# A change to a kernel

A Trainium2 kernel in Tile for eight cores. Each change is traced through the code before it is run; then its result is given, and at the end why.

## The inputs

From the reference program:

~~~python
D_MODEL = 1024
BATCH = 1
SEQ = 512
DEPTH = 2
CTX_LEN = 256
GRID_W = 64
ROPE_THETA = 10000.0
RMS_EPS = 1e-6
QBLK = 128
NEG_INF = -1e30
N_BRANCH = 3
MLA_HEADS = 8
MLA_NOPE = 64
MLA_ROPE = 32
MLA_V = 64
MLA_Q_RANK = 384
MLA_KV_RANK = 256
MLA_WIDTH = MLA_HEADS * MLA_V
MLA_SCALE = (MLA_NOPE + MLA_ROPE) ** -0.5
SWA_HEADS = 8
SWA_KV_HEADS = 2
SWA_GROUP = SWA_HEADS // SWA_KV_HEADS
SWA_HEAD_DIM = 64
SWA_WIDTH = SWA_HEADS * SWA_HEAD_DIM
SWA_KV_WIDTH = SWA_KV_HEADS * SWA_HEAD_DIM
WINDOW = 128
SWA_BAND = QBLK + 2 * WINDOW
SWA_SCALE = SWA_HEAD_DIM ** -0.5
AX_HEADS = 8
AX_KV_HEADS = 2
AX_GROUP = AX_HEADS // AX_KV_HEADS
AX_HEAD_DIM = 64
AX_WIDTH = AX_HEADS * AX_HEAD_DIM
AX_KV_WIDTH = AX_KV_HEADS * AX_HEAD_DIM
AX_SCALE = AX_HEAD_DIM ** -0.5
KV_SPLITS = (MLA_KV_RANK, MLA_ROPE, SWA_KV_WIDTH, SWA_KV_WIDTH, AX_KV_WIDTH, AX_KV_WIDTH)
Q_SPLITS = (MLA_Q_RANK, SWA_WIDTH, AX_WIDTH, MLA_WIDTH, SWA_WIDTH, AX_WIDTH, N_BRANCH * D_MODEL)
def setup_float32(seed: int = 0) -> dict:
    key = jax.random.key(0)
    ks = jax.random.split(key, 20)
    D = D_MODEL
    f32 = jnp.float32
    def nrm(k, shape, scale):
        return jax.random.normal(k, shape, f32) * scale
    return {
        'x': nrm(ks[0], (BATCH, SEQ, D), 1.0),
        'c': nrm(ks[1], (BATCH, D), 1.0),
        'ctx': nrm(ks[2], (BATCH, CTX_LEN, D), 1.0),
        'c_ctx': nrm(ks[3], (D,), 1.0),
        'ada_w': nrm(ks[4], (DEPTH, D, 3 * D), 0.5 * D ** -0.5),
        'ada_b': nrm(ks[5], (DEPTH, 3 * D), 0.02),
        'norm_w': 1.0 + nrm(ks[6], (DEPTH, D), 0.1),
        'w_in': nrm(ks[7], (DEPTH, D, IN_WIDTH), D ** -0.5),
        'mla_q_norm': 1.0 + nrm(ks[8], (DEPTH, MLA_Q_RANK), 0.1),
        'mla_w_uq': nrm(ks[9], (DEPTH, MLA_Q_RANK, MLA_HEADS * (MLA_NOPE + MLA_ROPE)), MLA_Q_RANK ** -0.5),
        'mla_kv_norm': 1.0 + nrm(ks[10], (DEPTH, MLA_KV_RANK), 0.1),
        'mla_w_ukv': nrm(ks[11], (DEPTH, MLA_KV_RANK, MLA_HEADS * (MLA_NOPE + MLA_V)), MLA_KV_RANK ** -0.5),
        'swa_sink': nrm(ks[12], (DEPTH, SWA_HEADS), 0.5),
        'ax_q_norm': 1.0 + nrm(ks[13], (DEPTH, AX_HEAD_DIM), 0.1),
        'ax_k_norm': 1.0 + nrm(ks[14], (DEPTH, AX_HEAD_DIM), 0.1),
        'w_o_mla': nrm(ks[15], (DEPTH, MLA_WIDTH, D), MLA_WIDTH ** -0.5),
        'w_o_swa': nrm(ks[16], (DEPTH, SWA_WIDTH, D), SWA_WIDTH ** -0.5),
        'w_o_ax': nrm(ks[17], (DEPTH, AX_WIDTH, D), AX_WIDTH ** -0.5),
        'w_out': nrm(ks[18], (DEPTH, D, D), D ** -0.5),
        'final_norm_w': 1.0 + nrm(ks[19], (D,), 0.1),
    }
def setup_float32(seed=0):
    import zlib
    import numpy as np
    out = dict(_drawn_inputs(seed))
    spreads = {}
    factors = {'ctx': 4.329,
     'ada_b': 7.68,
     'norm_w': 6.974,
     'mla_q_norm': 8.0,
     'mla_w_uq': 4.461,
     'mla_kv_norm': 8.0,
     'swa_sink': 8.0,
     'ax_q_norm': 8.0,
     'ax_k_norm': 8.0}
    for name, (base, spread) in spreads.items():
        noise = np.random.default_rng([zlib.crc32(name.encode()), seed]).standard_normal(out[name].shape)
        drawn = base * np.exp(spread * noise) if base else spread * noise
        out[name] = jnp.asarray(drawn.astype(out[name].dtype))
    for name, factor in factors.items():
        out[name] = (out[name] * factor).astype(out[name].dtype)
    return out
def setup_inputs():
    return {k: jnp.asarray(v).astype(jnp.bfloat16) for k, v in setup_float32(0).items()}
~~~

## The kernel

This version passes the check below. Parts that the changes do not touch are left out, as marked.

~~~python
import numpy as np
from concourse import mybir
import concourse.bass as bass
F32 = mybir.dt.float32
F16 = mybir.dt.float16
BF = mybir.dt.bfloat16
F32R = mybir.dt.float32r
AF = mybir.ActivationFunctionType
OP = mybir.AluOpType
AX = mybir.AxisListType
RG = [list(range(8))]
EPS = 1e-6
MLA_SCALE = 96 ** -0.5
def input_shard_spec():
    return {"ada_w": (None, None, ("core_a", "core_b", "hbm"))}
def _rope_cols(t, valid):
    row, col = t // 64, t % 64
    def tab(d):
        f = 10000.0 ** (-np.arange(0, d, 2, dtype=np.float32) / np.float32(d))
        f = f.astype(np.float32)
        ar = row[:, None].astype(np.float32) * f
        ac = col[:, None].astype(np.float32) * f
        cos = np.concatenate([np.cos(ar), np.cos(ar), np.cos(ac), np.cos(ac)], 1)
        sin = np.concatenate([-np.sin(ar), np.sin(ar), -np.sin(ac), np.sin(ac)], 1)
        cos = np.where(valid[:, None], cos, 1.0)
        sin = np.where(valid[:, None], sin, 0.0)
        return cos, sin
    c64, s64 = tab(32)
    c32, s32 = tab(16)
    return np.concatenate([c64, s64, c32, s32], 1).astype(np.float32)
def _tables():
    own = np.zeros((8, 96, 192), np.float32)
    for r in range(8):
        loc = np.arange(96)
        t = 128 * (loc % 6) + 16 * r + loc // 6
        valid = t < 512
        own[r] = _rope_cols(np.where(valid, t, 0), valid)
    tt = np.arange(512)
    qt = _rope_cols(tt, tt < 512).reshape(4, 128, 192).transpose(1, 0, 2).copy()
    import ml_dtypes
    i = np.arange(128)
    ident = np.eye(128, dtype=np.float32)
    low = np.where(i[None, :] < i[:, None], -1e30, 0.0).astype(np.float32)
    up = np.where(i[None, :] > i[:, None], -1e30, 0.0).astype(np.float32)
    cb = np.concatenate([ident, low, up], 1).astype(ml_dtypes.bfloat16)
    return own, qt, cb, ident.astype(np.float16), ident
def kernel(tc, ins, outs):
    nc = tc.nc
    V, S, P, G = nc.vector, nc.scalar, nc.tensor, nc.gpsimd
    pid = nc.sync.partition_id()
    own_np, qt_np, cb_np, i16_np, i32_np = _tables()
    own_d = nc.inline_tensor(own_np, name="rope_own")
    qt_d = nc.inline_tensor(qt_np, name="rope_q")
    cb_d = nc.inline_tensor(cb_np, name="const_bf")
    i16_d = nc.inline_tensor(i16_np, name="const_id16")
    i32_d = nc.inline_tensor(i32_np, name="const_id32")
    import contextlib
    es = contextlib.ExitStack()
    with es:
        sb = es.enter_context(tc.sbuf_pool(name="sb", bufs=1))
        tmp = es.enter_context(tc.sbuf_pool(name="tmp", bufs=2))
        ppA = es.enter_context(tc.psum_pool(name="ppA", bufs=2))
        ppZ = es.enter_context(tc.psum_pool(name="ppZ", bufs=2))
        ppB = es.enter_context(tc.psum_pool(name="ppB", bufs=2))
        def psA(shape=(128, 512), dt=F32):
            return ppA.tile(list(shape), dt, tag="a", name="pa")
        def psZ(shape, dt=F32):
            return ppZ.tile(list(shape), dt, tag="z", name="pz")
        def psB(shape=(128, 2, 512), dt=F32):
            return ppB.tile(list(shape), dt, tag="b", name="pb")
        def mm(out, lhsT, rhs, start, stop):
            P.matmul(out, lhsT, rhs, start=start, stop=stop, skip_group_check=True)
        def dma(out, in_):
            nc.sync.dma_start(out=out, in_=in_)
        def adma(out, in_):
            nc.scalar.dma_start(out=out, in_=in_)
        ET = mybir.EngineType
        es.enter_context(tc.manual_schedule(engines={ET.DVE, ET.SP, ET.PE}))
        vecc = sb.tile([16, 128], BF, name="vecc")
        vec = sb.tile([64, 128], BF, name="vec")
        cb = sb.tile([128, 384], BF, name="cb")
        identb, mlow, mup = cb[:, 0:128], cb[:, 128:256], cb[:, 256:384]
        ada = [sb.tile([128, 8, 384], BF, name="ada0", tag="ada"), None]
        xs = sb.tile([96, 1024], BF, name="xs", tag="xs")
        xv = ins["x"][0].rearrange("(q r p) d -> r q p d", q=4, r=8, p=16)
        cv = ins["ctx"][0].rearrange("(q r p) d -> r q p d", q=2, r=8, p=16)
        id16 = sb.tile([128, 128], F16, name="id16")
        adw0 = ins["ada_w"][0].rearrange("(k p) c -> p k c", p=128)
        dma(ada[0][:, 0:4], adw0[:, 0:4])
        adma(vecc[0:8], ins["c"][0].rearrange("(j p) -> j p", p=128))
        adma(vecc[8:16], ins["c_ctx"].rearrange("(j p) -> j p", p=128))
        adma(cb[:], cb_d[:, :])
        pidA = nc.scalar.partition_id()
        for q in range(4):
            (adma if q < 2 else dma)(xs[16 * q:16 * q + 16], xv[bass.ds(pidA if q < 2 else pid, 1), q].rearrange("o p d -> (o p) d"))
        for q in range(2):
            (adma if q < 1 else dma)(xs[64 + 16 * q:80 + 16 * q], cv[bass.ds(pidA if q < 1 else pid, 1), q].rearrange("o p d -> (o p) d"))
        dma(ada[0][:, 4:8], adw0[:, 4:8])
        dma(vec[0:48], ins["ada_b"].rearrange("l (j p) -> (l j) p", p=128))
        dma(vec[48:64], ins["norm_w"].rearrange("l (j p) -> (l j) p", p=128))
        W = {}
        def gate(dst, src):
            V.tensor_copy(dst, src)
        def load_tok(l, ks, g=None):
            if ks[0] == 0:
                W["tok"] = sb.tile([128, 8, 1184], BF, name="wtok", tag="wtok")
            wv = ins["w_in"][l].rearrange("(k p) c -> p k c", p=128)
            for k in ks:
                if g is not None:
                    gate(W["tok"][0:1, k, 0:1], g)
                dma(W["tok"][:, k:k + 2, :], wv[:, k:k + 2, 0:1184])
        def load_cols(l, key, width, parts, g=None):
            if key not in W or W[key][0] != l:
                W[key] = (l, sb.tile([128, 8, width], BF, name="w" + key))
            t = W[key][1]
            wv = ins["w_in"][l].rearrange("(k p) c -> p k c", p=128)
            for o, c0, wd in parts:
                if g is not None:
                    gate(t[0:1, 0, o:o + 1], g)
                dma(t[:, :, o:o + wd], wv[:, :, bass.ds(pid * wd + c0, wd)])
        QP = ((0, 1184, 64), (64, 1696, 64))
        ZP = ((128, 2208, 64), (192, 2720, 64), (256, 3232, 64))
        GP = ((0, 3744, 128), (128, 4768, 128), (256, 5792, 128))
        def load_small(l):
            W["uq"] = sb.tile([128, 3, 96], BF, name="wuq")
            dma(W["uq"][:], ins["mla_w_uq"][l].rearrange("(k p) c -> p k c", p=128)[:, :, bass.ds(pid * 96, 96)])
            W["ukv"] = sb.tile([128, 2, 128], BF, name="wukv")
            dma(W["ukv"][:], ins["mla_w_ukv"][l].rearrange("(k p) c -> p k c", p=128)[:, :, bass.ds(pid * 128, 128)])
            W["sink"] = sb.tile([128, 1], BF, name="wsink")
            dma(W["sink"][:], ins["swa_sink"][l:l + 1, bass.ds(pid, 1)].partition_broadcast(128).rearrange("p o c -> p (o c)"))
        def load_norms(l):
            W["na"] = sb.tile([128, 128], BF, name="wna")
            dma(W["na"][:, 0:64], ins["ax_q_norm"][l:l + 1, :].partition_broadcast(128).rearrange("p o c -> p (o c)"))
            dma(W["na"][:, 64:128], ins["ax_k_norm"][l:l + 1, :].partition_broadcast(128).rearrange("p o c -> p (o c)"))
            W["nc"] = sb.tile([96, 640], BF, name="wnc")
            dma(W["nc"][:, 0:384], ins["mla_q_norm"][l:l + 1, :].partition_broadcast(96).rearrange("p o c -> p (o c)"))
            dma(W["nc"][:, 384:640], ins["mla_kv_norm"][l:l + 1, :].partition_broadcast(96).rearrange("p o c -> p (o c)"))
        def load_o(l):
            W["o"] = sb.tile([128, 3, 4, 1024], BF, name="wo", tag="wo")
            G.tensor_copy(W["o"][64:65, 2, 0, 0:1], kB["m"][64:65, 0, 0:1])
            for b, nm in ((2, "w_o_ax"), (1, "w_o_swa"), (0, "w_o_mla")):
                dma(W["o"][:, b], ins[nm][l].rearrange("(k p) c -> p k c", p=128))
        def load_out(l):
            W["out"] = sb.tile([128, 8, 1024], BF, name="wout", tag="wout")
            wv = ins["w_out"][l].rearrange("(k p) c -> p k c", p=128)
            for k in range(0, 8, 4):
                dma(W["out"][:, k:k + 4, :], wv[:, k:k + 4, :])
        load_tok(0, (0, 2))
        qtab = sb.tile([128, 4, 192], F32, name="qtab")
        qtab = sb.tile([128, 4, 192], F32, name="qtab")
        rown = sb.tile([96, 192], F32, name="rown")
        eps = sb.tile([128, 1], F32, name="eps")
        G.memset(eps[:], EPS)
        ones_r = sb.tile([128, 128], F32R, name="ones_r")
        G.memset(ones_r[:].bitcast(F32), 1.0)
        vx = {}
        for b in "msa":
            vx[b] = sb.tile([128, 6, 65], F16, name="vx" + b)
            G.memset(vx[b][:, :, 64:65], 2.0)
        kB = {}
        for b, kk in (("m", 96), ("s", 64), ("a", 64)):
            kB[b] = sb.tile([kk + 1, 8, 96], F16, name="kBx" + b)
            G.memset(kB[b][kk:kk + 1], 1.0)
        dumm = sb.tile([128, 1], F32, name="dumm")
        S.activation(dumm[:], eps[:], AF.Tanh)
        def warm(n):
            pw = psZ((128, 384))
            for _ in range(n):
                mm(pw[:], identb, cb[:], True, True)
        def table(fn, src):
            S.activation(dumm[0:src.shape[0]], src, fn, scale=0.0, bias=eps[0:src.shape[0]])
        pv = psA((128, 16), BF)
        P.transpose(pv[:], vecc[:, :], identb[0:16, 0:16])
        vc = sb.tile([128, 16], F32, name="vc")
        V.tensor_copy(vc[:], pv[:])
        th = tmp.tile([128, 16], F32, name="th")
        S.activation(th[:], vc[:], AF.Tanh, scale=0.5)
        table(AF.Sqrt, th[:, 0:1])
        sc2 = tmp.tile([128, 16], F32, name="sc2")
        V.scalar_tensor_tensor(sc2[:], th[:], 1.0, vc[:], OP.add, OP.mult)
        V.tensor_scalar_mul(sc2[:], sc2[:], 0.5)
        cs = sb.tile([128, 8, 4], F16, name="cs")
        scv = sc2[:].rearrange("p (t j) -> p j t", t=2)
        V.tensor_copy(cs[:, :, 0:2], scv)
        V.tensor_tensor(cs[:, :, 2:4], scv, cs[:, :, 0:2], OP.subtract)
        vt = sb.tile([128, 64], F32, name="vt")
        def mods(l):
            pm = psA((128, 3, 4))
            for i in range(3):
                for k in range(8):
                    mm(pm[:, i, :], ada[l][:, k, 128 * i:128 * i + 128], cs[:, k, :], k == 0, k == 7)
            mlo = tmp.tile([128, 3, 2], F32, name="mlo")
            V.tensor_copy(mlo[:], pm[:, :, 2:4])
            msrc = sb.tile([128, 3, 2], F32, name=f"msrc{l}")
            V.tensor_tensor(msrc[:], pm[:, :, 0:2], mlo[:], OP.add)
            mall = sb.tile([128, 8, 6], F32, name=f"mall{l}")
            return msrc, (mall[:], msrc[:].rearrange("p a b -> p (a b)"), "repeat", "R p f -> S p R f", {})
        def mods_end(l, item):
            mv = item[0].rearrange("p r (i g) -> p (r i) g", g=2)
            bias = vt[:, 24 * l:24 + 24 * l]
            nw = vt[:, 48 + 8 * l:56 + 8 * l]
            M = sb.tile([128, 24, 2], F32, name=f"M{l}")
            V.tensor_tensor(M[:], mv, bias.unsqueeze(2).to_broadcast([128, 24, 2]), OP.add)
            V.scalar_tensor_tensor(M[:, 8:16, :], M[:, 8:16, :], 1.0, nw.unsqueeze(2).to_broadcast([128, 8, 2]), OP.add, OP.mult)
            V.tensor_scalar_mul(M[:, 16:24, :], M[:, 16:24, :], 0.5)
            ME = sb.tile([128, 24, 6], F32, name=f"ME{l}")
            V.tensor_copy(ME[:, :, 0:4], M[:, :, 0:1].to_broadcast([128, 24, 4]))
            V.tensor_copy(ME[:, :, 4:6], M[:, :, 1:2].to_broadcast([128, 24, 2]))
            return ME
        def xchg(*groups):
            outs_ = [it[0] for g in groups for it in g]
            with tc.collective(replica_groups=RG, shared_outs=outs_, sems=len(groups)) as cc:
                incs = []
                for sem, items in zip(cc.sems, groups):
                    incs.append(0)
                    for dst, src, kind, pat, sizes in items:
                        incs[-1] += cc.remote_dma_broadcast_einops(dst, src, remote_sem=sem, sizes=sizes, **{kind: pat})
                for sem, inc, items in zip(cc.sems, incs, groups):
                    cc.wait_inc(sem, inc, acquire=[it[0] for it in items])
        xT0 = []
        for hf in range(2):
            px = psA((128, 4, 96), BF)
            for j in range(4):
                P.transpose(px[:, j, :], xs[:, 512 * hf + 128 * j:512 * hf + 128 * j + 128], identb[0:96, 0:96])
            xt_ = sb.tile([128, 4, 96], F32, name=f"xT0{hf}", tag=f"xT0{hf}")
            V.tensor_copy(xt_[:].rearrange("d j (p q) -> d j q p", q=6), px[:].rearrange("d j (q p) -> d j q p", q=6))
            xT0.append(xt_)
        M = [None, None]
        cosq = sb.tile([128, 6, 2, 64], F32, name="cosq")
        sinq = sb.tile([128, 4, 2, 64], F32, name="sinq")
        kc = sb.tile([96, 4, 64], F32, name="kc")
        ks_ = sb.tile([96, 4, 64], F32, name="ks")
        rqm = qtab[:, :, 128:192]
        def swp(ap):
            return ap.rearrange("p (a s d) -> p a s d", a=2, s=2)
        def tables(l):
            na = W["na"]
            wk = na[0:96, 64:128]
            if l == 0:
                V.tensor_copy(kc[:, 0:2], rown[:, 0:64].unsqueeze(1).to_broadcast([96, 2, 64]))
                V.tensor_copy(ks_[:, 0:2], rown[:, 64:128].unsqueeze(1).to_broadcast([96, 2, 64]))
            V.tensor_tensor(kc[:, 2, :], rown[:, 0:64], wk, OP.mult)
            for s in range(2):
                V.tensor_tensor(swp(ks_[:, 2, :])[:, :, s], swp(rown[:, 64:128])[:, :, s], swp(wk)[:, :, 1 - s], OP.mult)
            V.tensor_copy(kc[:, 3, :], kc[:, 2, :])
            V.tensor_copy(ks_[:, 3, :], ks_[:, 2, :])
# ... lines 247 to 250 left out
                V.tensor_copy(sinq[:, :, 0], qtab[:, :, 64:128])
                G.memset(cosq[:, 4:6, 0], 1.0)
                V.tensor_copy(cosq[:, 4:6, 1], wq.unsqueeze(1).to_broadcast([128, 2, 64]))
            V.tensor_tensor(cosq[:, 0:4, 1], qtab[:, :, 0:64], wq.unsqueeze(1).to_broadcast([128, 4, 64]), OP.mult)
            for a in range(2):
                for s in range(2):
                    o0, i0 = 32 * a + 16 * s, 32 * a + 16 * (1 - s)
                    V.tensor_tensor(sinq[:, :, 1, o0:o0 + 16], qtab[:, :, 64 + o0:80 + o0],
                                    wq[:, i0:i0 + 16].unsqueeze(1).to_broadcast([128, 4, 16]), OP.mult)
        def blk(ap):
            return ap.rearrange("p r (t q) -> p (r t) q", q=6)
        A2A = "R p S f -> S p R f"
        A2AV = "R (p q) S f -> S (R p) q f"
        A2AT = "R (S p) q d -> S (q p) R d"
        wi = {"m": 0, "s": 1, "a": 2}
        def start0():
            msrc, mit = mods(0)
            load_tok(0, (4, 6), msrc[0:1, 0, 0:1])
            dma(id16[:], i16_d[:, :])
            dma(rown[:], own_d[bass.ds(pid, 1)].rearrange("o p d -> (o p) d"))
            load_norms(0)
            load_cols(0, "qz", 320, QP)
            dma(qtab[:], qt_d[:, :, :])
            load_small(0)
            xchg([mit])
            pv2 = psA((128, 64), BF)
            P.transpose(pv2[:], vec[:, :], identb[0:64, 0:64])
            V.tensor_copy(vt[:], pv2[:])
            return mit
        def layer(l, xT):
            hl = l == 0
            nparts = 2 if hl else 1
            nT = 96 if l == 0 else 64
            nj = 6 if l == 0 else 4
            nq = 768 if l == 0 else 512
            jgroups = ((0, 4), (4, 2)) if nj == 6 else ((0, 4),)
            M_ = M[1]
            pr = psA((128, 96))
            for hf in range(2):
                sq = tmp.tile([128, 4, 96], F32R, name=f"sq{hf}", tag=f"t3b{hf}", bufs=1)
                S.activation(sq[:], xT[hf][:], AF.Square)
                for j in range(4):
                    mm(pr[:], ones_r[:], sq[:, j, :], (hf == 0) and (j == 0), (hf == 1) and (j == 3))
            if hl:
                mit0 = start0()
            warm(14)
            rs = tmp.tile([128, 96], F32, name="rs", bufs=1)
            S.activation(rs[:], pr[:], AF.Sqrt, scale=1.0 / 1024, bias=eps[:])
            V.reciprocal(rs[:], rs[:])
            h = tmp.tile([128, 8, 96], F32, name="h", tag="t3a", bufs=1)
            hh = sb.tile([128, 8, 96], F16, name="hh")
            if hl:
                hlo = sb.tile([128, 8, 96], F16, name="hlo", tag="hlo")
            def q4(t, hf):
                return t[:, 4 * hf:4 * hf + 4, :]
            def pq(ap):
                return ap.rearrange("d j (p q) -> d j p q", q=6)
            def mb(o, hf):
                return M_[:, o + 4 * hf:o + 4 * hf + 4, :].unsqueeze(2).to_broadcast([128, 4, 16, 6])
            rsb = rs[:].unsqueeze(1).to_broadcast([128, 4, 96])
            for hf in range(2):
                if hl:
                    V.tensor_tensor(q4(h, hf), xT[hf][:], rsb, OP.mult)
                else:
                    V.tensor_tensor(pq(q4(h, hf)), pq(xT[hf][:]), mb(8, hf), OP.mult)
            if hl:
                M_ = M[0] = mods_end(0, mit0)
            for hf in range(2):
                if hl:
                    V.tensor_tensor(pq(q4(h, hf)), pq(q4(h, hf)), mb(8, hf), OP.mult)
                else:
                    V.tensor_tensor(q4(h, hf), q4(h, hf), rsb, OP.mult)
                V.tensor_tensor(pq(q4(hh, hf)), pq(q4(h, hf)), mb(0, hf), OP.add)
            Hh = sb.tile([128, 8, 8, 96], F16, name="Hh")
            xi = [[(Hh[:], hh[:], "repeat", "R p k t -> S p k R t", {})]]
            if hl:
                for hf in range(2):
                    V.tensor_tensor(pq(q4(h, hf)), pq(q4(h, hf)), mb(0, hf), OP.add)
                    V.tensor_tensor(q4(hlo, hf), q4(h, hf), q4(hh, hf), OP.subtract)
                Hl = sb.tile([128, 8, 8, 96], F16, name="Hl", tag="wo")
                xi.append([(Hl[:], hlo[:], "repeat", "R p k t -> S p k R t", {})])
            xchg(*xi)
            if hl:
                tables(0)
                load_cols(0, "qz", 320, ZP, hlo[0:1, 0, 0:1])
            wt = W["tok"]
            pts = []
            segs = ((416, 800), (0, 416), (800, 1184))
            def tokseg(n, part):
                a, b = segs[n]
                if part == 0:
                    pts.append((psB if n < 2 else psA)((96, b - a)))
                    for k in range(8):
                        mm(pts[n][:], hh[:, k, :], wt[:, k, a:b], k == 0, (k == 7) and not hl)
                elif hl:
                    o = pts[n][:]
                    if a == 416:
                        o, a, b = pts[n][:, 128:256], 544, 672
                    for k in range(8):
                        mm(o, hlo[:, k, :], wt[:, k, a:b], False, k == 7)
            tokseg(0, 0)
            tokseg(1, 0)
            tokseg(0, 1)
            tokseg(1, 1)
            tokseg(2, 0)
            svp, akp, avp = pts[0][:, 0:128], pts[0][:, 128:256], pts[0][:, 256:384]
            ckv, kr, skp = pts[1][:, 0:256], pts[1][:, 256:288], pts[1][:, 288:416]
            ss = tmp.tile([96, 2], F32, name="ss")
            ssc = tmp.tile([96, 2], F32, name="ssc")
            junk = tmp.tile([96, 384], F32, name="junk", tag="junk", bufs=1)
            for g in range(2):
                S.activation(junk[:, 0:64], akp[:, 64 * g:64 * g + 64], AF.Square, accum_out=ss[:, g:g + 1])
            S.activation(ss[:], ss[:], AF.Sqrt, scale=1.0 / 64, bias=eps[0:96])
            V.reciprocal(ss[:], ss[:])
            kBs = sb.tile([64, 2, 8, 96], F16, name="kBs", tag="kBs")
            if hl:
                kAs = sb.tile([128, 2, 8, 96], F16, name="kAs", tag="gsrc")
            vsrc = {}
            def heads(t, b):
                return t[:, b].rearrange("p (g s) t -> p g s t", g=2)
            def kchain(b, src):
                bi = "sa".index(b)
                s3 = src.rearrange("p (g d) -> p g d", g=2)
                Kr = tmp.tile([96, 2, 64], F32, name="Kr", bufs=1)
                Kt = tmp.tile([96, 2, 64], F32, name="Kt", bufs=1)
# ... lines 376 to 384 left out
                if hl:
                    K3 = tmp.tile([96, 2, 3, 64], F16, name="K3", tag="K3" + b, bufs=1)
# ... lines 387 to 389 left out
                K1 = tmp.tile([96, 2, 64], F16, name="K1", tag="K3" + b, bufs=1)
                S.copy(K1[:], Kr[:])
                return K1
            def kcopy(b, K3):
                bi = "sa".index(b)
                if hl:
                    pk = ppZ.tile([128, 4, 96], F16, tag="z", name="pk")
# ... lines 397 to 402 left out
                else:
                    pk = ppZ.tile([64, 2, 96], F16, tag="z", name="pk")
# ... lines 405 to 409 left out
            for b, src in (("a", avp), ("s", svp)):
                vsrc[b] = sb.tile([96, 2, 4, 64], F16, name="v" + b)
# ... lines 412 to 420 left out
            def tokj(Ht, j, k):
                return blk(Ht[:, k])[:, :, j]
            pq_ = psB((128, 2, 4, 128))
            def qproj(Ht):
                for j in range(nj):
                    for k in range(8):
                        mm(pq_[:, j // 4, j % 4, :], tokj(Ht, j, k), wh[:, k, 0:128],
                           (k == 0) and Ht is Hh and j % 4 == 0, (k == 7) and (Ht is not Hh or not hl))
            qproj(Hh)
            if hl:
                qproj(Hl)
            q32 = tmp.tile([128, nj, 2, 64], F32, name="q32", tag="q32", bufs=1)
            for j0, n in jgroups:
                S.copy(q32[:, j0:j0 + n].rearrange("p j b d -> p j (b d)"), pq_[:, j0 // 4, 0:n])
            zt = sb.tile([128, 6, 192], F32, name="zt")
            tz = sb.tile([128, 6, 192], F16, name="tzz")
            def zproj(j):
                pz = psZ((128, 2, 192))
                for jj in range(2):
                    for k in range(8):
                        mm(pz[:, jj, :], tokj(Hh, j + jj, k), wh[:, k, 128:320], k == 0, k == 7)
                S.copy(zt[:, j:j + 2, :], pz[:])
            gsrc = sb.tile([128, 8, 3, nT], F16, name="gsrc", tag="gsrc")
            gd = sb.tile([128, 8, 3, nT], F16, name="gd")
            fillq = []
            inatt = [False]
            def fill(n):
                for _ in range(n):
                    if fillq:
                        fillq.pop(0)()
# ... lines 451 to 453 left out
                def unit(k0):
                    if k0 == 0:
                        st["p"] = (psA if inatt[0] else psZ)((128, 384 if nT == 96 else 512))
                    for k in range(k0, k0 + 2):
                        rhs = Hh[:, k, 4 * hf:4 * hf + 4, :] if nT == 96 else blk(Hh[:, k])[:, :, 0:4]
                        mm(st["p"][:], W["g"][1][:, k, c0:c0 + 128], rhs, k == 0, k == 7)
                    if k0 == 6:
                        src = st["p"][:].rearrange("p (r t) -> p r t", t=nT)
                        if nT == 96:
                            S.activation(gsrc[:, 4 * hf:4 * hf + 4, b, :], src, AF.Tanh, scale=0.5)
                        else:
                            S.activation(gsrc[:, :, b, :], src, AF.Tanh, scale=0.5)
# ... lines 466 to 469 left out
            KR = tmp.tile([96, 2, 32], F32, name="KR", bufs=1)
# ... lines 471 to 474 left out
            KRh = tmp.tile([96, nparts, 32], F16, name="KRh", bufs=1)
# ... lines 476 to 484 left out
            rsc = tmp.tile([96, 2], F32, name="rsc")
            V.reciprocal(rsc[:], ssc[:])
            cn = tmp.tile([96, 640], F32, name="cn", tag="t3c", bufs=1)
            V.scalar_tensor_tensor(cn[:, 384:640], ckv, rsc[:, 1:2], W["nc"][:, 384:640], OP.mult, OP.mult)
            V.scalar_tensor_tensor(cn[:, 0:384], cq, rsc[:, 0:1], W["nc"][:, 0:384], OP.mult, OP.mult)
            cn16 = tmp.tile([96, nparts, 640], F16, name="cn16", tag="t3d", bufs=1)
# ... lines 491 to 493 left out
            csrc = sb.tile([128, nparts * 5, 96], F16, name="csrc")
            if not hl:
                zproj(0)
            for i in range(nparts):
# ... lines 498 to 506 left out
            krs = sb.tile([64, 96], F16, name="krs")
            S.copy(krs[0:32 * nparts, :], pkr[0:32 * nparts, :])
            C = sb.tile([128, nparts * 5, 8, 96], F16, name="C", tag="wout")
            kmh = sb.tile([96, 8, 96], F16, name="kmh")
            gr = {"a": [], "s": []}
            kA = {}
            for b in "as":
                bi = "sa".index(b)
                if hl:
                    kA[b] = sb.tile([128, 8, 96], F16, name="kA_" + b)
                    gr[b].append((kA[b][:], kAs[:, bi], "rearrange", A2A, {}))
                gr[b].append((kB[b][0:64], kBs[:, bi], "rearrange", A2A, {}))
            gv_ = [(vx[b][:, :, 0:64], vsrc[b][:].rearrange("p g s d -> p (g s) d"), "rearrange", A2AV, {"q": 6}) for b in "as"]
            g2 = [(C[:], csrc[:], "repeat", "R p k t -> S p k R t", {})]
            if hl:
                g2.append((kmh[64:96], krs[0:32], "repeat", "R p f -> S p R f", {}))
                g2.append((kB["m"][64:96], krs[32:64], "repeat", "R p f -> S p R f", {}))
            else:
                g2.append((kB["m"][64:96], krs[0:32], "repeat", "R p f -> S p R f", {}))
            xchg(gr["a"] + gr["s"], gv_ + g2)
            for j in range(0 if hl else 2, nj, 2):
                zproj(j)
            qsq = tmp.tile([128, nj, 64], F32, name="qsq", tag="junk", bufs=1)
            V.tensor_tensor(qsq[:], q32[:, :, 1, :], q32[:, :, 1, :], OP.mult)
            qss = tmp.tile([128, nj], F32, name="qss")
            V.tensor_reduce(qss[:], qsq[:], AX.X, OP.add)
            qrt = tmp.tile([128, nj], F32, name="qrt")
            S.activation(qrt[:], qss[:], AF.Sqrt, scale=1.0 / 64, bias=eps[:])
            table(AF.Tanh, qrt[:, 0:1])
            qrs = tmp.tile([128, nj], F32, name="qrs")
            qt = tmp.tile([128, 512], F32, name="qt", tag="t3c", bufs=1)
            qf = q32[:, 0:4].rearrange("p j b d -> p (j b d)")
            qv = qf.rearrange("p (n s d) -> p n s d", s=2, d=16)
            tv = qt[:].rearrange("p (n s d) -> p n s d", s=2, d=16)
            sv4 = sinq[:].rearrange("p j b d -> p (j b d)").rearrange("p (n s d) -> p n s d", s=2, d=16)
            for s in range(2):
                V.tensor_tensor(tv[:, :, s, :], qv[:, :, 1 - s, :], sv4[:, :, s, :], OP.mult)
            V.tensor_tensor(q32[:].rearrange("p j b d -> p (j b d)"), q32[:].rearrange("p j b d -> p (j b d)"),
                            cosq[:, 0:nj].rearrange("p j b d -> p (j b d)"), OP.mult)
            V.tensor_tensor(qf, qf, qt[:], OP.add)
            V.reciprocal(qrs[:], qrt[:])
            V.tensor_tensor(q32[:, :, 1, :], q32[:, :, 1, :], qrs[:].unsqueeze(2).to_broadcast([128, nj, 64]), OP.mult)
            QS = tmp.tile([128, nj, 2, nparts, 64], F16, name="QS", bufs=1)
            qA, qB = {}, {}
            def qfin(b):
                bi = "sa".index(b)
                S.activation(QS[:, :, bi, 0, :], q32[:, :, bi], AF.Copy, scale=0.125)
                if hl:
                    V.scalar_tensor_tensor(QS[:, :, bi, 1, :], q32[:, :, bi], 0.125, QS[:, :, bi, 0, :], OP.mult, OP.subtract)
            def qtr(b):
                bi = "sa".index(b)
                if hl:
                    qA[b] = sb.tile([128, nq], F16, name="qA" + b)
                qB[b] = sb.tile([65, 768], F16, name="qB" + b)
                for j0, n in jgroups:
                    c0 = 128 * j0
                    pp = psA((64 * nparts, 128 * n), F16)
                    for jj in range(n):
                        P.transpose(pp[:, 128 * jj:128 * jj + 128], QS[:, j0 + jj, bi].rearrange("p h d -> p (h d)"), id16[:, :])
                    if hl:
                        V.tensor_copy(qA[b][:, c0:c0 + 128 * n], pp[:])
                    S.copy(qB[b][0:64, c0:c0 + 128 * n], pp[0:64, :])
            sinkf = tmp.tile([128, 2], F32, name="sinkf")
            V.tensor_copy(sinkf[:, 0:1], W["sink"][:])
            V.tensor_scalar_mul(sinkf[:, 1:2], sinkf[:, 0:1], -1.0)
            er = tmp.tile([128, 6], F32, name="er")
            kdim = {"m": 96, "s": 64, "a": 64}
            NM = {}
            def maxunits(b):
                kk = kdim[b]
                if not hl:
                    mq, mk = qB[b][0:kk, :], kB[b][0:kk]
                elif b == "m":
                    mq, mk = qB["m"][0:96, :], kmh[:]
                else:
                    mq, mk = qA[b][:, :], kA[b][:]
                band = b == "s"
                nm = tmp.tile([128, 6], F32, name="nm")
                mkb = blk(mk)
                def unit(j):
                    qj = mq[:, 128 * j:128 * j + 128]
                    if j >= 4:
                        pp = psA((128, 2, 256))
                        for jj in range(2):
                            mm(pp[:, jj], mq[:, 128 * (4 + jj):128 * (5 + jj)], mkb[:, :, 4:6], True, True)
                        V.tensor_reduce(nm[:, 4:6], pp[:], AX.X, OP.max, negate=True)
                    elif not band:
                        pp = psB((128, 2, 512))
                        for hf in range(2):
                            mm(pp[:, hf, 0:384], qj, mk[:, 4 * hf:4 * hf + 4, :], True, True)
                        V.tensor_reduce(nm[:, j:j + 1], pp[:, :, 0:384], AX.XY, OP.max, negate=True)
                    else:
                        lo, hi = max(j - 1, 0), min(j + 2, 4)
                        nb = 128 * (hi - lo)
                        pp = psB((128, 1024))
                        mm(pp[:, 0:nb].rearrange("p (b n) -> p b n", n=128), qj,
                           mkb[:, :, lo:hi].rearrange("p n b -> p b n"), True, False)
                        for kb, msk in ((j - 1, mlow), (j + 1, mup)):
                            if lo <= kb < hi:
                                mm(pp[:, 128 * (kb - lo):128 * (kb - lo) + 128], identb, msk, False, False)
                        for cc_ in range(2):
                            mm(pp[:, nb + 128 * cc_:nb + 128 * cc_ + 128], qj, mkb[:, :, 4 + cc_], nb + 128 * cc_ == 512, True)
                        V.tensor_reduce(nm[:, j:j + 1], pp[:, 0:nb + 256], AX.X, OP.max, negate=True)
                def last():
                    nm16 = tmp.tile([128, 6], F16, name="nm16", tag="nm16" + b)
                    NM[b] = nm16
                    if band:
                        V.tensor_scalar(nm16[:, 0:nj], nm[:, 0:nj], sinkf[:, 1:2], None, OP.min)
                        S.activation(er[:, 0:nj], nm16[:, 0:nj], AF.Exp, bias=sinkf[:, 0:1])
                    else:
                        V.tensor_copy(nm16[:, 0:nj], nm[:, 0:nj])
                us = [lambda j=j: unit(j) for j in ((0, 1, 2, 3, 4) if nj == 6 else range(4))]
                return us + [last]
            def row(b):
                kk = kdim[b]
                nm16 = NM[b]
                for j0, n in jgroups:
                    pr_ = psA((1, 128 * n))
                    for jj in range(n):
                        mm(pr_[:, 128 * jj:128 * jj + 128], nm16[:, j0 + jj:j0 + jj + 1], id16[:, :], True, True)
                    (V.tensor_copy if j0 else S.copy)(qB[b][kk:kk + 1, 128 * j0:128 * (j0 + n)], pr_[:])
            def ctok(j, k):
                return blk(C[:, k])[:, :, j]
            m32 = tmp.tile([128, nj, 96], F32, name="m32", tag="t3a", bufs=1)
            def uq():
                for j0, n in jgroups:
                    pm_ = psA((128, n, 96))
                    for j in range(n):
                        for i in range(nparts):
                            for k in range(3):
                                mm(pm_[:, j, :], ctok(j0 + j, 5 * i + k), W["uq"][:, k, :], (i == 0) and (k == 0), (k == 2) and (i == nparts - 1))
                    S.copy(m32[:, j0:j0 + n], pm_[:])
            QM = tmp.tile([128, nj, nparts, 96], F16, name="QM", tag="t3d", bufs=1)
            qB["m"] = sb.tile([97, 768], F16, name="qBm")
            if hl:
                qml = sb.tile([96, nq], F16, name="qml", tag="hlo")
            def mchain():
                mt = tmp.tile([128, 4, 32], F32, name="mt", bufs=1)
                mr = m32[:, 0:4, 64:96]
                for a in range(2):
                    for s in range(2):
                        i0, o0 = 16 * a + 8 * (1 - s), 16 * a + 8 * s
                        V.tensor_tensor(mt[:, :, o0:o0 + 8], mr[:, :, i0:i0 + 8], rqm[:, :, 32 + o0:40 + o0], OP.mult)
                V.tensor_tensor(mr, mr, rqm[:, :, 0:32], OP.mult)
                V.tensor_tensor(mr, mr, mt[:], OP.add)
                S.activation(QM[:, :, 0, :], m32[:], AF.Copy, scale=MLA_SCALE)
                if hl:
                    V.scalar_tensor_tensor(QM[:, :, 1, :], m32[:], MLA_SCALE, QM[:, :, 0, :], OP.mult, OP.subtract)
            def mtr():
                for j0, n in jgroups:
                    c0 = 128 * j0
                    for i in range(nparts):
                        pp = psA((96, 128 * n), F16)
                        for jj in range(n):
                            P.transpose(pp[:, 128 * jj:128 * jj + 128], QM[:, j0 + jj, i, :], id16[:, :])
                        if i == 0:
                            S.copy(qB["m"][0:96, c0:c0 + 128 * n], pp[:])
                        else:
                            V.tensor_copy(qml[:, c0:c0 + 128 * n], pp[:])
            def ukv():
                for hf in range(2):
                    pk_ = psZ((64, 384))
                    for i in range(nparts):
                        for k in range(2):
                            mm(pk_[:], W["ukv"][:, k, 0:64], C[:, 5 * i + 3 + k, 4 * hf:4 * hf + 4, :],
                               (i == 0) and (k == 0), (k == 1) and (i == nparts - 1))
                    src = pk_[:].rearrange("p (r t) -> p r t", r=4)
                    r4 = slice(4 * hf, 4 * hf + 4)
                    if hl:
                        S.copy(kmh[0:64, r4], src)
                        V.tensor_tensor(kB["m"][0:64, r4], src, kmh[0:64, r4], OP.subtract)
                    else:
                        S.copy(kB["m"][0:64, r4], src)
                pvm = psA((128, 6, 64))
                for c in range(6):
                    for k in range(2):
                        mm(pvm[:, c, :], ctok(c, 3 + k), W["ukv"][:, k, 64:128], k == 0, k == 1)
                S.copy(vx["m"][:, :, 0:64], pvm[:])
            OZ, OT = {}, {}
            def zst(b):
                zi = 64 * wi[b]
                V.scalar_tensor_tensor(zt[:, 0:nj, zi:zi + 64], tz[:, 0:nj, zi:zi + 64], 1.0,
                                       zt[:, 0:nj, zi:zi + 64], OP.add, OP.mult)
            def attend(b, side=(), hooks={}):
                side = list(side)
                fill(len(fillq) % 4)
                inatt[0] = True
                if not hl:
                    passes = [(kB[b][:], qB[b][:])]
                elif b == "m":
                    passes = [(kmh[:], qB["m"][0:96, :]), (kmh[:], qml[:, :]), (kB["m"][:], qB["m"][:])]
                else:
                    passes = [(kA[b][:], qA[b][:, :]), (kB[b][:], qB[b][:])]
                band = b == "s"
                PT = tmp.tile([128, 6, 512], F16, name="PT", tag="PT")
                po = psA((128, nj, 65))
                first = True
                def pv(j, c, lhsT, stop):
                    nonlocal first
                    mm(po[:, j, :], lhsT, vx[b][:, c, :], first, stop)
                    first = False
                def rng(c):
                    return (max(c - 1, 0), min(c + 2, 4)) if band and c < 4 else (0, 4)
                def st(c):
                    lo, hi = rng(c)
                    w = 128 * (hi - lo)
                    sc = psZ((128, w))
                    for pi, (kt_, qt_) in enumerate(passes):
                        mm(sc[:], blk(kt_)[:, :, c], qt_[:, 128 * lo:128 * hi], pi == 0, pi == len(passes) - 1)
                    if band and c < 4:
                        for qb_, msk in ((c + 1, mup), (c - 1, mlow)):
                            if lo <= qb_ < hi:
                                mm(sc[:, 128 * (qb_ - lo):128 * (qb_ - lo) + 128], identb, msk, False, True)
                    S.activation(PT[:, c, 0:w], sc[:], AF.Exp)
                def pvs(c):
                    lo, hi = rng(c)
                    for j in range(lo, hi):
                        pv(j, c, PT[:, c, 128 * (j - lo):128 * (j - lo) + 128], False)
                steps = [lambda c=c: st(c) for c in (4, 5, 0, 1, 2, 3)]
                after = [lambda c=c: pvs(c) for c in (4, 5, 0, 1, 2, 3)]
                if nj == 6:
                    def stc():
                        sc = psZ((128, 2, 256))
                        for c in range(2):
                            for pi, (kt_, qt_) in enumerate(passes):
                                mm(sc[:, c, :], blk(kt_)[:, :, 4 + c], qt_[:, 512:768], pi == 0, pi == len(passes) - 1)
                        S.activation(PTc[:], sc[:], AF.Exp)
                    def pvc():
                        for c in range(2):
                            for j in range(2):
                                pv(4 + j, 4 + c, PTc[:, c, 128 * j:128 * j + 128], False)
                    PTc = tmp.tile([128, 2, 256], F16, name="PTc", bufs=1)
# ... lines 739 to 755 left out
                den = tmp.tile([128, 6], F32, name="den")
# ... lines 757 to 762 left out
                on = tmp.tile([128, nj, 64], F32, name="on", tag="tz")
                V.tensor_tensor(on[:], po[:, :, 0:64], den[:, 0:nj].unsqueeze(2).to_broadcast([128, nj, 64]), OP.mult)
                osrc = sb.tile([128, nj, 64], F16, name="osrc" + b)
                V.tensor_tensor(osrc[:], on[:], zt[:, 0:nj, zi:zi + 64], OP.mult)
                OT[b] = sb.tile([nT, 8, 64], F16, name="OT" + b)
                return (OT[b][:], osrc[:], "rearrange", A2AT, {"p": 16})
            yacc = [tmp.tile([128, 4, nT], F32, name=f"yacc{hf}", tag=f"t3b{hf}", bufs=1) for hf in range(2)]
            y16 = [sb.tile([128, 4, nT], F16, name=f"y16{hf}") for hf in range(2)]
            def otr(b):
                pO = psA((128, 4, nT), F16)
                for kc_ in range(4):
                    P.transpose(pO[:, kc_, :], OT[b][:, 2 * kc_:2 * kc_ + 2, :].rearrange("t r d -> t (r d)"), id16[0:nT, 0:nT])
                OZ[b] = sb.tile([128, 4, nT], F16, name="OZ" + b)
                S.copy(OZ[b][:].rearrange("f k (p q) -> f k q p", q=nj), pO[:].rearrange("f k (q p) -> f k q p", q=nj))
            def finish(b, n_):
                if b == "m":
                    table(AF.Sqrt, OZ[b][:, 0, 0:1])
                for hf in range(2):
# ... lines 781 to 788 left out
                    else:
                        t_ = tmp.tile([128, 4, nT], F32, name="ty", tag="tz")
# ... lines 791 to 793 left out
            if hl:
                ada[1] = sb.tile([128, 8, 384], BF, name="ada1", tag="ada")
                dma(ada[1][:], ins["ada_w"][1].rearrange("(k p) c -> p k c", p=128))
                load_tok(1, (0, 2, 4, 6))
            qfin("a")
            if not hl:
                fill(6)
            qtr("a")
# ... lines 802 to 836 left out
            def mid():
                zst("m")
                if hl:
                    tables(1)
                    qtables(1)
            def mid2():
                otr("s")
                if hl:
                    M[1] = mods_end(1, mit1)
# ... lines 846 to 862 left out
            for hf in range(2):
                pp = pw_[hf]
                xt_ = sb.tile([128, 4, nT], F32, name=f"xT{l + 1}{hf}", tag=f"xT{(l + 1) % 2}{hf}")
# ... lines 866 to 875 left out
        id32 = sb.tile([128, 128], F32, name="id32")
        dma(id32[:], i32_d[:, :])
        x2 = layer(1, x1)
        fnw = sb.tile([64, 1024], BF, name="fnw", tag="kBs")
        dma(fnw[:], ins["final_norm_w"][:].unsqueeze(0).partition_broadcast(64).rearrange("p o c -> p (o c)"))
        fs = tmp.tile([64, 2], F32, name="fs")
        fj = tmp.tile([64, 1024], F32, name="fj", tag="PT")
        pfs = []
        for hf in range(2):
# ... lines 885 to 889 left out
        fr = tmp.tile([64, 1], F32, name="fr")
# ... lines 891 to 895 left out
        for hf in range(2):
            cs_ = slice(512 * hf, 512 * hf + 512)
            fo = sb.tile([64, 512], BF, name=f"fo{hf}", tag=("hh", "hlo")[hf])
            V.scalar_tensor_tensor(fo[:], pfs[hf][:], fr[:], fnw[:, cs_], OP.mult, OP.mult)
            fall = sb.tile([64, 8, 512], BF, name=f"fall{hf}", tag=("wtok", "wout")[hf])
# ... lines 901 to 903 left out
        for hf in range(2):
# ... lines 905 to 908 left out
~~~

## The check

Each version is built for the chip and then run in the instruction-level simulator with its race detector on. The run must end, and the outputs must be finite and agree with the reference within bounds. A version can fail by a data race, a semaphore race, a deadlock, NaN or inf, wrong values, a read of memory that it has not written, or a refusal by the build. The simulator fills memory that was never written with NaN and refuses most reads of bytes that still belong to an earlier tile. Tile gives a tile its slot at its first write; tiles of one tag take their slots in the order in which the code first writes them, while other ready work may be reordered; a deadlock over slots is found when the kernel is built. The race detector takes semaphore waits and drains, with what follows from them, as order. Queue order serves between TensorE's matmuls and transposes, except in the row-tile case below; on another engine it does not order a compute instruction's write after an earlier compute instruction's read, whatever the distance. It also counts as data races, when nothing orders them, two engines on one PSUM bank and 32-partition quadrant, reads included; two matmuls from different row tiles of one tiling mode into one bank and quadrant; and two Pool instructions in which different Q7 cores both read or both write the same 16 partitions, the cores being counted from each operand's start partition. A wait on an engine's compute instruction covers its earlier compute instructions. Most reads of SBUF or PSUM bytes last written under another tensor's name are refused, padding included.

## Change 1, to the kernel above

~~~diff
--- before.py
+++ after.py
@@ -48,6 +48,7 @@
     nc = tc.nc
     V, S, P, G = nc.vector, nc.scalar, nc.tensor, nc.gpsimd
     pid = nc.sync.partition_id()
+    pidG = nc.gpsimd.partition_id()
     own_np, qt_np, cb_np, i16_np, i32_np = _tables()
     own_d = nc.inline_tensor(own_np, name="rope_own")
     qt_d = nc.inline_tensor(qt_np, name="rope_q")
@@ -86,16 +87,15 @@
         cv = ins["ctx"][0].rearrange("(q r p) d -> r q p d", q=2, r=8, p=16)
         id16 = sb.tile([128, 128], F16, name="id16")
         adw0 = ins["ada_w"][0].rearrange("(k p) c -> p k c", p=128)
-        dma(ada[0][:, 0:4], adw0[:, 0:4])
         adma(vecc[0:8], ins["c"][0].rearrange("(j p) -> j p", p=128))
         adma(vecc[8:16], ins["c_ctx"].rearrange("(j p) -> j p", p=128))
         adma(cb[:], cb_d[:, :])
-        pidA = nc.scalar.partition_id()
+        for q in range(2):
+            nc.gpsimd.dma_start(out=xs[64 + 16 * q:80 + 16 * q], in_=cv[bass.ds(pidG, 1), q].rearrange("o p d -> (o p) d"))
         for q in range(4):
-            (adma if q < 2 else dma)(xs[16 * q:16 * q + 16], xv[bass.ds(pidA if q < 2 else pid, 1), q].rearrange("o p d -> (o p) d"))
-        for q in range(2):
-            (adma if q < 1 else dma)(xs[64 + 16 * q:80 + 16 * q], cv[bass.ds(pidA if q < 1 else pid, 1), q].rearrange("o p d -> (o p) d"))
-        dma(ada[0][:, 4:8], adw0[:, 4:8])
+            dma(xs[16 * q:16 * q + 16], xv[bass.ds(pid, 1), q].rearrange("o p d -> (o p) d"))
+        for k in (0, 4):
+            adma(ada[0][:, k:k + 4], adw0[:, k:k + 4])
         dma(vec[0:48], ins["ada_b"].rearrange("l (j p) -> (l j) p", p=128))
         dma(vec[48:64], ins["norm_w"].rearrange("l (j p) -> (l j) p", p=128))
         W = {}
@@ -159,7 +159,9 @@
             G.memset(vx[b][:, :, 64:65], 2.0)
         kB = {}
         for b, kk in (("m", 96), ("s", 64), ("a", 64)):
-            kB[b] = sb.tile([kk + 1, 8, 96], F16, name="kBx" + b)
+            kB[b] = sb.tile([128 if kk == 64 else kk + 1, 8, 96], F16, name="kBx" + b)
+            if kk == 64:
+                G.memset(kB[b][kk:], 0.0)
             G.memset(kB[b][kk:kk + 1], 1.0)
         dumm = sb.tile([128, 1], F32, name="dumm")
         S.activation(dumm[:], eps[:], AF.Tanh)
@@ -285,14 +287,14 @@
             nq = 768 if l == 0 else 512
             jgroups = ((0, 4), (4, 2)) if nj == 6 else ((0, 4),)
             M_ = M[1]
+            if hl:
+                mit0 = start0()
             pr = psA((128, 96))
             for hf in range(2):
                 sq = tmp.tile([128, 4, 96], F32R, name=f"sq{hf}", tag=f"t3b{hf}", bufs=1)
                 S.activation(sq[:], xT[hf][:], AF.Square)
                 for j in range(4):
                     mm(pr[:], ones_r[:], sq[:, j, :], (hf == 0) and (j == 0), (hf == 1) and (j == 3))
-            if hl:
-                mit0 = start0()
             warm(14)
             rs = tmp.tile([128, 96], F32, name="rs", bufs=1)
             S.activation(rs[:], pr[:], AF.Sqrt, scale=1.0 / 1024, bias=eps[:])
@@ -320,12 +322,14 @@
                     V.tensor_tensor(pq(q4(h, hf)), pq(q4(h, hf)), mb(8, hf), OP.mult)
                 else:
                     V.tensor_tensor(q4(h, hf), q4(h, hf), rsb, OP.mult)
+            for hf in range(2):
                 V.tensor_tensor(pq(q4(hh, hf)), pq(q4(h, hf)), mb(0, hf), OP.add)
             Hh = sb.tile([128, 8, 8, 96], F16, name="Hh")
             xi = [[(Hh[:], hh[:], "repeat", "R p k t -> S p k R t", {})]]
             if hl:
                 for hf in range(2):
                     V.tensor_tensor(pq(q4(h, hf)), pq(q4(h, hf)), mb(0, hf), OP.add)
+                for hf in range(2):
                     V.tensor_tensor(q4(hlo, hf), q4(h, hf), q4(hh, hf), OP.subtract)
                 Hl = sb.tile([128, 8, 8, 96], F16, name="Hl", tag="wo")
                 xi.append([(Hl[:], hlo[:], "repeat", "R p k t -> S p k R t", {})])
@@ -557,7 +561,9 @@
                 bi = "sa".index(b)
                 if hl:
                     qA[b] = sb.tile([128, nq], F16, name="qA" + b)
-                qB[b] = sb.tile([65, 768], F16, name="qB" + b)
+                qB[b] = sb.tile([128, 768], F16, name="qB" + b)
+                if not hl:
+                    G.memset(qB[b][64:128, 0:nq], 0.0)
                 for j0, n in jgroups:
                     c0 = 128 * j0
                     pp = psA((64 * nparts, 128 * n), F16)
@@ -575,7 +581,7 @@
             def maxunits(b):
                 kk = kdim[b]
                 if not hl:
-                    mq, mk = qB[b][0:kk, :], kB[b][0:kk]
+                    mq, mk = (qB[b][:, :], kB[b][:]) if kk == 64 else (qB[b][0:kk, :], kB[b][0:kk])
                 elif b == "m":
                     mq, mk = qB["m"][0:96, :], kmh[:]
                 else:
@@ -696,7 +702,7 @@
                 elif b == "m":
                     passes = [(kmh[:], qB["m"][0:96, :]), (kmh[:], qml[:, :]), (kB["m"][:], qB["m"][:])]
                 else:
-                    passes = [(kA[b][:], qA[b][:, :]), (kB[b][:], qB[b][:])]
+                    passes = [(kA[b][:], qA[b][:, :]), (kB[b][0:65], qB[b][0:65, :])]
                 band = b == "s"
                 PT = tmp.tile([128, 6, 512], F16, name="PT", tag="PT")
                 po = psA((128, nj, 65))
~~~

### Trace

1. The diff in order.
 - `pidG`: a partition id held by GpSimd.
 - Loads: `xs[64:96]` (ctx) from GpSimd, `xs[0:64]` from SP, both `ada[0]` halves from ACT; `pidA` goes.
 - `kB["s"]`, `kB["a"]`: 65 to 128 partitions, new Pool memset of rows 64..127 to 0.
 - `start0()` moves ahead of the `pr` matmuls; this touches PSUM tag "a".
 - Two loops over `hf` are split (`hh`, `hlo`).
 - `qB[b]` for s and a: 65 to 128 partitions; layer 1 memsets `qB[b][64:128, 0:nq]`.
 - `maxunits` in layer 1 takes all 128 rows for s and a; the `attend` passes of layer 0 are cut to `[0:65]`.

2. Loads. `xs` is [96,1024]. The ctx trips q=0,1 fill rows 64..79 and 80..95; the x trips q=0..3 fill rows 0..15 up to 48..63. All 96 rows are written once, the same rows as before. Source and destination are both BF, so nothing casts. The Trainium skill's DMA page lists plain DMAs from GpSimd as software-generated. The register in `bass.ds(pidG, 1)` comes from GpSimd and is used on GpSimd's DMA; the ones left on `dma` use `pid`, from SP. Does anyone still read `pidA`? No printed line does. The readers of `xs`, `P.transpose(px[:, j, :], xs[...])`, get waits on all three queues from Tile.

3. `ada[0]`: k=0 writes `[:, 0:4]` and k=4 writes `[:, 4:8]`. `mods(0)` reads k=0..7, so every slice has a writer. The DMA waits for no earlier tile, as it is the first writer of tag "ada". Neither ACT copy casts or transposes.

4. `kB`. For s: `G.memset(kB[b][64:], 0.0)` covers rows 64..127, then `G.memset(kB[b][64:65], 1.0)` rewrites row 64. Do two Pool instructions let different cores write one group of 16 partitions? Cores count from each operand's start: both start at 64, so the first core serves 64..79 in both, and the overlap at row 64 belongs to one core. The write-after-write is also a dependency that Tile tracks. Final content: row 64 is 1, rows 65..127 are 0. For m the `if` is false and the tile stays at 97 rows.

5. Who else writes `kB["s"]`? The exchange item is `(kB[b][0:64], kBs[:, bi], ...)`, rows 0..63 in both layers, with 64 partitions on each side still. So rows 64..127 keep their values through layer 1, under the same tile name, since `kB` is allocated once outside `layer`. Space: 8*96*2 = 1536 bytes per partition before and after; fewer partitions already reserved those bytes on all 128.

6. `start0()` earlier. Tag "a" has two slots. First-write order before: pv, px, px, pr, pm, pv2. Now: pv, px, px, pm, pv2, pr, landing in slots 0,1,0,1,0,1. pm needs px0's reader-side peer freed by `V.tensor_copy(xt_...)`, queued on DVE before. pr needs pm's slot, freed by `V.tensor_copy(mlo...)` and `V.tensor_tensor(msrc...)`, both within `mods`.

7. Does a cycle form with PE, DVE and SP kept in order? PE: pm matmuls (wait for ACT-queue `ada`), pv2 transpose (waits for `vec`, put on SP before any gated load), then pr (waits for the ACT Square of `xT`). DVE: `xt_` copies, `mlo`, `msrc`, two gates, vt. The gates need `msrc` only. SP: gated `load_tok(0, (4, 6), ...)`, then constant loads. None needs pr. The sent data `msrc` does not depend on pr either, and `mods_end(0, mit0)`, the reader of `mall`, still stands after the `rs` lines. The order is acyclic.

8. Does `start0` read something that was only made in the skipped part? It uses `ada[0]`, `cs`, `identb`, `vec`, `W`; all written earlier. `sq` has tag t3b0/t3b1, which nothing in `start0` uses. No lost wait.

9. Split loops. Layer 0: h0*=, h1*= each in its trip, then hh0, hh1, then h0+=, h1+=, then hlo0, hlo1. `hh` must see h before the second add: `V.tensor_tensor(pq(q4(hh, hf)), ...)` precedes it in code. hlo = h - hh uses the added h. Values match the old order. The write of h after its read by `hh` is on one engine, where queue order is not enough; the semaphore comes from Tile's tracked WAR dependency. Layer 1 has the h loop and then hh, likewise intact.

10. `qB` in layer 0: `S.copy(qB[b][0:64, ...])` and row 64 from `row`. Rows 65..127 are never written. Are they read? `passes` now has `qB[b][0:65, :]` and `kB[b][0:65]`, and `stc` slices that same view at 512:768. `maxunits` there uses `qA`/`kA`. Unwritten rows stay unread.

11. `qB` in layer 1: a new tile of the same tag. Memset covers rows 64..127, columns 0..511; `nq` = 512. `S.copy` writes rows 0..63 of columns 0..511. Reads in `maxunits`: j=0 columns 0..127, j=3 columns 384..511; `range(4)` never reaches j>=4. `attend` reads `qt_[:, 128*lo:128*hi]`, at most 512, and `stc` needs `nj == 6`. Columns 512..767 are not touched, so nothing stale is read.

12. Values at row 64. In `maxunits`, q row 64 is 0 and k row 64 is 1: adds 0. `row(b)` writes -max there, but it needs `NM[b]` from `last()`, after the reductions of those matmuls; Tile also orders that ACT write after the PE reads and after the memset. In `attend` the row adds nm*1 as before; rows 65..127 add 0*0. No NaN enters.

13. Legality. Contraction is 128 on both operands, starting at partition 0; output shapes are unchanged. In the band case K=64 matmuls and K=128 mask matmuls formerly shared a bank; now all are 128 rows. The Pool memset is to SBUF, F16, start 64. Its slot wait is on layer 0's readers of `qB`, which do not depend on layer 1.

14. The left-out lines of `attend` and lines 802 to 836 cannot be checked for further uses of `qB`; the printed uses all agree. The riskiest new access is layer 1's 128-row read of `qB` and `kB`, closed by `G.memset(qB[b][64:128, 0:nq], 0.0)` and `G.memset(kB[b][kk:], 0.0)`. A pass is forecast; residual doubt lies with the GpSimd register-addressed loads and Pool's free scheduling.

Verdict before the run: it passes the check (chance of passing: 86 in 100).

### Result

The version passed the check.

## Why change 1 passed

A near version read memory that it had not written, or went out of bounds:

~~~text
concourse.bass_interp.WorkerFailure: Worker process crashed during simulation: 1 (exit code 1), 3 (exit code 1), 4 (exit code 1), 5 (exit code 1), 7 (exit code 1)
Worker 1 raised ValueError: xs_117: access pattern [[16384, 4], [1, 16384]] at element offset 0, with 2-byte elements, spans bytes [0, 32768) of each partition, counted from the tensor's first byte there, but the tensor's bytes there are [0, 2048). On trn2 a run past the end does not wrap into the next partition: it lands on whatever is allocated after the tensor in the same one. Keep the access inside the tensor, or allocate one tensor that covers the whole range
[cut]
~~~

From that version to this one:

~~~diff
--- before.py
+++ after.py
@@ -49,4 +49,5 @@
     V, S, P, G = nc.vector, nc.scalar, nc.tensor, nc.gpsimd
     pid = nc.sync.partition_id()
+    pidG = nc.gpsimd.partition_id()
     own_np, qt_np, cb_np, i16_np, i32_np = _tables()
     own_d = nc.inline_tensor(own_np, name="rope_own")
@@ -87,9 +88,11 @@
         id16 = sb.tile([128, 128], F16, name="id16")
         adw0 = ins["ada_w"][0].rearrange("(k p) c -> p k c", p=128)
-        dma(xs[0:64].rearrange("(q p) d -> q p d", p=16), xv[bass.ds(pid, 1)].rearrange("o q p d -> (o q) p d"))
-        dma(xs[64:96].rearrange("(q p) d -> q p d", p=16), cv[bass.ds(pid, 1)].rearrange("o q p d -> (o q) p d"))
         adma(vecc[0:8], ins["c"][0].rearrange("(j p) -> j p", p=128))
         adma(vecc[8:16], ins["c_ctx"].rearrange("(j p) -> j p", p=128))
         adma(cb[:], cb_d[:, :])
+        for q in range(2):
+            nc.gpsimd.dma_start(out=xs[64 + 16 * q:80 + 16 * q], in_=cv[bass.ds(pidG, 1), q].rearrange("o p d -> (o p) d"))
+        for q in range(4):
+            dma(xs[16 * q:16 * q + 16], xv[bass.ds(pid, 1), q].rearrange("o p d -> (o p) d"))
         for k in (0, 4):
             adma(ada[0][:, k:k + 4], adw0[:, k:k + 4])
@@ -285,4 +288,6 @@
             jgroups = ((0, 4), (4, 2)) if nj == 6 else ((0, 4),)
             M_ = M[1]
+            if hl:
+                mit0 = start0()
             pr = psA((128, 96))
             for hf in range(2):
@@ -291,6 +296,4 @@
                 for j in range(4):
                     mm(pr[:], ones_r[:], sq[:, j, :], (hf == 0) and (j == 0), (hf == 1) and (j == 3))
-            if hl:
-                mit0 = start0()
             warm(14)
             rs = tmp.tile([128, 96], F32, name="rs", bufs=1)
~~~

The easiest place to break was the split load of `xs`. The near version filled it through `xs[0:64].rearrange("(q p) d -> q p d", p=16)`. The message shows that view as `[[16384, 4], [1, 16384]]`: dim 0 has 4 entries stepping 16384 elements, which is 16 rows of 1024, and the 16 rows of each block became a run of 16384 elements, 32768 bytes, inside one partition. The tensor holds 2048 bytes there.

The message gives the last part of the rule, and the Trainium skill's SBUF and DMA pages the whole: an operand's partitions come from dim 0 alone, and later dims run on inside the partition.

This version writes `xs[16 * q:16 * q + 16]` and `xs[64 + 16 * q:80 + 16 * q]`, one DMA per q. Dim 0 steps one row and the blocking stays on the DRAM side, in `xv[bass.ds(pid, 1), q]`. Trips 0..3 and 0..1 cover all 96 rows.

The other risk is the 128-row read of `kB` and `qB` in layer 1. `G.memset(kB[b][kk:], 0.0)` and `G.memset(qB[b][64:128, 0:nq], 0.0)` write those rows first, and layer 0 is held to `[0:65]`.

On a chip. No chip run of this version is shown, and a pass in the simulator leaves that open.

The trace in hindsight. The forecast was right. Steps 2, 4, 10 and 11 decided it: all 96 rows of `xs` are written, and every widened row read in layer 1 is written first.

Step 6 is badly worded in "pm needs px0's reader-side peer freed": the order pv, px0, px1, pm alternates slots 0,1,0,1, so pm takes slot 1 from px0 itself, once px0's own `V.tensor_copy(xt_...)` has read it. Its "pr needs pm's slot" is true: pv2 takes px1's slot 0 and pr takes pm's slot 1.

Step 2 tested coverage and dtype but never the partition step of the destination, the fault of the near version. It is also false in "all three queues": after the change `xs` is loaded from GpSimd and SP only, and ACT no longer writes it. Step 14 rested on left-out lines; the pass settles its doubts about the GpSimd loads and Pool's scheduling in the simulator.

To carry over. When a DMA into SBUF is split or merged, check that partitions come from dim 0 of the SBUF view alone; a `(q p) d -> q p d` view of a tile does not, so block with separate DMAs or on the DRAM side.
